# A change to a kernel

A Trainium2 kernel in raw Bass. Each change is traced through the code before it is run; then its result is given, and at the end why.

## The inputs

From the reference program:

~~~python
D_MODEL = 1024
BATCH = 1
SEQ = 256
DEPTH = 2
CHUNK = 64
Q_BLOCK = 128
MEM_LEN = 256
A_HEADS = 8
A_HEAD_DIM = 64
A_LEFT_CHUNKS = 8
A_BAND = (A_LEFT_CHUNKS + 1) * CHUNK
A_REL_MIN = -(CHUNK - 1)
A_REL_MAX = 256
A_REL_SIZE = A_REL_MAX - A_REL_MIN + 1
B_HEADS = 8
B_Q_LORA = 384
B_KV_LORA = 256
B_NOPE = 64
B_ROPE = 32
B_V = 64
ROPE_BASE = 10000.0
C_HEADS = 8
C_HEAD_DIM = 64
N_BRANCHES = 3
BRANCH_WIDTH = 512
A_COLS = 3 * A_HEADS * A_HEAD_DIM
B_COLS = B_Q_LORA + B_KV_LORA + B_ROPE
C_COLS = 3 * C_HEADS * C_HEAD_DIM
GATE_COLS = N_BRANCHES * D_MODEL
IN_COLS = A_COLS + B_COLS + C_COLS + C_HEADS + GATE_COLS
XA_HEADS = 4
XA_HEAD_DIM = 128
FFN_HIDDEN = ((8 * D_MODEL // 3 + 255) // 256) * 256
LN_EPS = 1e-5
RMS_EPS = 1e-6
CTX_LEN = 256
GRID_W = 64
A_WIDTH = 512
A_GROUPS = 4
CHUNK_2 = 128
B_QK_DIM = 64
B_V_DIM = 2 * B_QK_DIM
B_WIDTH = B_HEADS * B_V_DIM
QK_COLS = 2 * B_HEADS * B_QK_DIM
ROPE_THETA = 10000.0
C_WIDTH = 512
CONV_W = 3
N_BRANCH = 3
A_U = 0
def setup_inputs(seed=0):
    out = dict(first_inputs(seed))
    for name, value in second_inputs(seed + 1).items():
        if name != "x":
            out[name + "_2"] = value
    return out
def setup_inputs(seed=0):
    import zlib
    import numpy as np
    out = dict(_drawn_inputs(seed))
    spreads = {}
    factors = {'b_gate': 8.0,
     'b_q_norm': 8.0,
     'b_kv_norm': 8.0,
     'norm1_g_2': 4.497,
     'norm2_g_2': 18.791,
     'sgu_ln_g_2': 49.944,
     'sgu_b_2': 49.648,
     'q_norm_g_2': 29.551,
     'k_norm_g_2': 34.774,
     'lam_q1_2': 3.299,
     'lam_k1_2': 200.0,
     'lam_q2_2': 6.346,
     'lam_k2_2': 200.0,
     'subln_g_2': 200.0,
     'ffn_conv_b_2': 20.447}
    for name, (base, spread) in spreads.items():
        noise = np.random.default_rng([zlib.crc32(name.encode()), seed]).standard_normal(out[name].shape)
        drawn = base * np.exp(spread * noise) if base else spread * noise
        out[name] = __import__('jax').numpy.asarray(drawn.astype(out[name].dtype))
    for name, factor in factors.items():
        out[name] = (out[name] * factor).astype(out[name].dtype)
    return out
~~~

## The kernel

This version passes the check below. Parts that the changes do not touch are left out, as marked.

~~~python
from collections import Counter
from contextlib import ExitStack
import numpy as np
import concourse.bass as bass
from concourse import mybir
F32, F32R, I32, BF16 = mybir.dt.float32, mybir.dt.float32r, mybir.dt.int32, mybir.dt.bfloat16
ALU, ACT, AX = mybir.AluOpType, mybir.ActivationFunctionType, mybir.AxisListType
P, D, T, L = 128, 1024, 256, 2
KD = D // P
CH = 512
SLOTS, RAWS, UNIT = 4, 7, 1024
FFN = 2816
# ... lines 13 to 25 left out
P2 = dict(norm1=0, norm2=8, sgu_g=16, q_g=20, k_g=21, sub_g=22, conv=23, ffn_conv=35, ada_b=211)
NP2 = 259
C1 = dict(ident=0, ones=128, chunk=256, causal=640, invf=1024, sign=1025, quarter=1026, turn=1027, pick=1028)
# ... lines 29 to 33 left out
GATES = 0
BQ, BK, BV, CQ, CK, CV = 24, 32, 40, 44, 48, 52
TMP, LAT, KR, LSQ, FT = 56, 60, 65, 66, 60
# ... lines 37 to 43 stand in the diff
DIFF_BEFORE_V = [1, 2, 1, 1] * (STEPS // 4)
BEFORE_T = [1] * HEADS
BEFORE_V = [2] * 6 + [1] * 18
# ... lines 47 to 171 left out
class Count:
    def __init__(self):
        self.seen = Counter()
    def next(self, sem, n=1, view=""):
        self.seen[(sem.name, view)] += n
        return self.seen[(sem.name, view)]
    def ahead(self, sem, n=1, view=""):
        return self.seen[(sem.name, view)] + n
    def skip(self, sem, n=1, view=""):
# ... lines 181 to 187 left out
def build(nc, a, split, n_first):
    n_units = len(split)
    order = np.cumsum([0] + split).tolist()
    with ExitStack() as ctx:
        def sb(name, words, dt=F32, parts=P):
            return ctx.enter_context(nc.sbuf_tensor(name, [parts, words], dt))
        x = sb("x", KD * T)
        in_hi, in_lo = sb("in_hi", KD * T, F32R), sb("in_lo", KD * T, F32R)
        Z = sb("Z", 72 * T)
        br_hi, br_lo = sb("br_hi", 16 * T, F32R), sb("br_lo", 16 * T, F32R)
        raw = [sb(f"raw{i}", UNIT) for i in range(RAWS)]
        whi = [sb(f"whi{i}", UNIT, F32R) for i in range(SLOTS)]
        wlo = [sb(f"wlo{i}", UNIT, F32R) for i in range(SLOTS)]
        q_st, qk_inv = sb("q_st", 2 * T), sb("qk_inv", 64)
        probs = sb("probs", 4 * CH)
        ytok = sb("ytok", 4 * T)
        c1, c2 = sb("c1", NC1), sb("c2", NC2 + 4)
        rope_t = sb("rope_t", T)
        par1_all, par2_all = sb("par1_all", L * NP1), sb("par2_all", L * NP2)
        mods_all, mod = sb("mods_all", L * 48 * 2), sb("mod", 48)
        mscale = sb("mscale", 16)
        silc, silc_wide = sb("silc", 16), sb("silc_wide", KD * 32)
        small = sb("small", 256)
# ... lines 211 to 216 stand in the diff
            return ctx.enter_context(nc.semaphore(name))
        hi_ready = sem("hi_ready")
        lo_pool = sem("lo_pool")
        units_used = sem("units_used")
        x_ready = sem("x_ready")
        x_hi = sem("x_hi")
        inputs_ready = sem("inputs_ready")
        resid_ready = sem("resid_ready")
        resid2 = sem("resid2")
# ... lines 226 to 231 stand in the diff
        inverse_wide = sem("inverse_wide")
        tiles_done = sem("tiles_done")
        ctx_sq = sem("ctx_sq")
# ... lines 235 to 312 left out
        lin_free = [sem(f"lin_free{i}") for i in range(2)]
        def zt(i, n=1):
            return Z[:, i * T:(i + n) * T]
        def three(ap, n):
            return ap.rearrange("p (n t) -> p n t", n=n)
        def over(ap, n, parts=P):
            return ap.unsqueeze(1).to_broadcast([parts, n, T])
# ... lines 320 to 336 left out
        context = zt(VL, 8)
# ... lines 338 to 355 left out
        def prob(g):
            c = g % 2 * CH
            return (probs[:, c:c + P], probs[:, c + P:c + SW])
        probs_tr = probs[:, 2 * CH:3 * CH]
        mean_out = aux[:, 0, 0:T]
        def square_sums(b):
# ... lines 362 to 373 stand in the diff
            t = Count()
            for dst, src, sem in ((x[:, :], a["x_t"], x_landed), (silc[:, :], a["c_pair"], c_landed), (par2_all[:, :], a["par2"], par_landed),
# ... lines 376 to 378 left out
            for i in range(n_units):
# ... lines 380 to 384 left out
                if i == n_first:
                    sp.dma_start(context, a["ctx_t"]).then_inc(ctx_landed, 16)
# ... lines 387 to 391 left out
        def _(pool):
            for i in range(n_units):
                if split[i]:
                    s = order[i] % SLOTS
                    pool.wait_ge(hi_ready, order[i] + 1)
                    pool.tensor_tensor(wlo[s][:, :], raw[i % RAWS][:, :], whi[s][:, :].bitcast(F32), ALU.subtract).then_inc(lo_pool, 1)
        @block.tensor
        def _(pe):
            t = Count()
            n = [0]
            ident, ones = c1[:, 0:128], c1[:, 128:256]
# ... lines 403 to 414 left out
            def product(out, wh, wl, xh, xl, start, stop):
                pe.matmul(out, wh, xh, start=start, stop=False, skip_group_check=True)
                pe.matmul(out, wh, xl, start=False, stop=False, skip_group_check=True)
                return pe.matmul(out, wl, xh, start=False, stop=stop, skip_group_check=True)
            def feature_units(p, kn=KD, kper=2, base=0, src=None, width=CH, tiles=((0, P), (P, P), (2 * P, P), (3 * P, P)), fresh=(),
                              after=()):
# ... lines 421 to 430 stand in the diff
                                         tile(xh, base + k), tile(xl, base + k), k == 0 and j % 2 == 0, k == kn - 1)
                    mm.then_inc(units_used, 1)
                    if k0 // kper in after:
                        after[k0 // kper]()
                    yield
            def feature_chunk(*args, **kw):
                run(feature_units(*args, **kw))
            def token_product(out, xh, xl, wh, wl, start, stop):
                pe.matmul(out, xh, wh, start=start, stop=False, skip_group_check=True)
                pe.matmul(out, xh, wl, start=False, stop=False, skip_group_check=True)
                return pe.matmul(out, xl, wh, start=False, stop=stop, skip_group_check=True)
            def token_units(p, src=None, after=(), fresh=()):
# ... lines 443 to 452 stand in the diff
                            mm = token_product(lin[:, p, tt * CH:(tt + 1) * CH], xh[:, s], xl[:, s], wh[:, w], wl[:, w],
                                               k == 0, k == KD - 1)
                    mm.then_inc(units_used, 1)
                    if k0 // 2 in after:
                        after[k0 // 2]()
                    yield
            def token_chunk(*args, **kw):
                run(token_units(*args, **kw))
            def wide_unit(out, k, kn, src):
                xh, xl = src
                wh, wl = next_unit()
                for j in range(KD):
# ... lines 465 to 479 left out
            def mixer_out():
                for k in range(KD - 2):
                    if k in (0, KD // 2):
                        pe.wait_ge(inputs_ready, t.next(inputs_ready))
# ... lines 484 to 486 left out
            def mean_quarters(first, last):
                for q in range(first, last):
                    pe.wait_ge(resid_ready, t.next(resid_ready))
                    for k in (2 * q, 2 * q + 1):
                        mm = pe.matmul(mean_out, ones, x[:, k * T:(k + 1) * T], start=(k == 0), stop=(k == KD - 1))
                if last == 4:
                    mm.then_inc(mean_ready, 1)
            def token_sums(tiles, b, squared=sq_ready):
                for q in range(4):
                    pe.wait_ge(squared, t.next(squared))
                    for k in (2 * q, 2 * q + 1):
                        for tt in range(2):
                            mm = pe.matmul(square_sums(b)[:, tt:tt + 1], zt(tiles + k)[:, tt * P:(tt + 1) * P], ones[:, 0:1],
                                           start=(k == 0 and tt == 0), stop=(k == KD - 1), skip_group_check=True)
                mm.then_inc(var_ready, 1)
            def spread_inverse(b):
                pe.wait_ge(inverse_ready, t.next(inverse_ready))
                for tt in range(2):
# ... lines 505 to 511 stand in the diff
                        wh, wl = next_unit()
                        for j in range(KD):
                            mm = product(aux_tile(j), wh[:, j * P:(j + 1) * P],
# ... lines 515 to 521 stand in the diff
                    pe.matmul(aux[:, b, :].rearrange("p (n t) -> p n t", n=8),
                              zero_w[:, 0:1].to_broadcast([P, P]), zero_w[:, :].unsqueeze(1).to_broadcast([P, 8, 64]), start=True, stop=False, skip_group_check=True)
                for i in range(NCH // 2 - 1):
                    feature_chunk(1)
                    down(2 * i % 3)
                    feature_chunk(0)
                    down((2 * i + 1) % 3)
                feature_chunk(1)
                feature_chunk(0)
                down((NCH - 3) % 3)
                down((NCH - 2) % 3)
                pe.wait_ge(hid_lo, t.next(hid_lo))
                for h in range(2):
                    last_blocks(aux_tile, (NCH - 1) % 3 * 2, h, (br_hi, br_lo))
# ... lines 536 to 542 left out
            def modulation_units(p, middle=None, o=0):
                if o == 0:
                    pe.wait_ge(lin_free[p], t.next(lin_free[p]))
# ... lines 546 to 569 left out
            def transposes(g):
                p = prob(g)
                pe.wait_ge(mod_row, t.next(mod_row))
                pe.wait_ge(mod_added, t.ahead(mod_added, g))
# ... lines 574 to 578 left out
            def values(g):
# ... lines 580 to 582 left out
                if g % 2 == 0 and g:
                    pe.wait_ge(y_lo_done, t.ahead(y_lo_done, g // 2))
# ... lines 585 to 588 left out
                pe.matmul(aux[r:r + 64, 3, P:T], v[:, CH + h * 64:CH + (h + 1) * 64], probs_tr[:, T:T + P],
                          start=False, stop=True, skip_group_check=True).then_inc(pv_done, 1)
            def latent_means():
                pe.wait_ge(sq_ready, t.next(sq_ready))
# ... lines 593 to 596 left out
            def forget_queries():
                pe.wait_ge(f_sum, t.next(f_sum))
                pe.wait_ge(lin_free[0], t.next(lin_free[0]))
# ... lines 600 to 603 left out
            def forget_keys(part):
                pe.wait_ge(lin_free[0], t.next(lin_free[0]))
# ... lines 606 to 609 left out
            def first_fill():
# ... lines 611 to 619 left out
                for u in range(3):
                    wh, wl = next_unit()
                    for s in range(2):
                        p, k = divmod(2 * u + s, 3)
                        if k == 0:
                            pe.wait_ge(lin_free[p], t.next(lin_free[p]))
# ... lines 626 to 631 left out
                pe.wait_ge(lin_free[0], t.next(lin_free[0]))
# ... lines 633 to 641 left out
                pe.wait_ge(lin_free[1], t.next(lin_free[1]))
# ... lines 643 to 654 left out
                for i, (kind, n, d) in enumerate(LATE):
                    if kind == "gate":
                        yield from feature_units((i + 1) % 2, after={1: lambda: forget_keys(1)} if i == 0 else ())
                    else:
                        if d == 0:
                            pe.wait_ge(y_lo_done, t.ahead(y_lo_done, 4 * n + 4))
# ... lines 661 to 674 left out
            def memory_values(h):
                if h:
                    pe.wait_ge(y_lo_done, t.ahead(y_lo_done, h))
# ... lines 678 to 688 left out
            def first_layer(l):
# ... lines 690 to 711 left out
                pe.wait_ge(inputs_ready, t.next(inputs_ready))
# ... lines 713 to 735 left out
                pe.wait_ge(lin_free[0], t.next(lin_free[0]))
                pe.wait_ge(lin_free[1], t.next(lin_free[1]))
# ... lines 738 to 745 left out
                after = {1: norm_columns}
# ... lines 747 to 751 left out
            def norm_with_modulation():
# ... lines 753 to 758 left out
                token_sums(LNSQ, 1)
# ... lines 760 to 762 left out
            def norm_columns():
                pe.wait_ge(mod_row, t.next(mod_row, 2))
                for i in range(2):
                    for j in range(4):
                        mm = pe.matmul(lin[:, 1, i * CH + 2 * j:i * CH + 2 * j + 2], ytok[:, i * CH + j * P:i * CH + (j + 1) * P],
                                       c1[:, C1["pick"]:C1["pick"] + 2], start=True, stop=True)
# ... lines 769 to 780 stand in the diff
                    pe.wait_ge(free, t.ahead(free))
                if t.ahead(qk_done, 0):
                    pe.wait_ge(qk_done, t.ahead(qk_done, 0))
# ... lines 784 to 809 left out
            def diff_values(n, kts):
                h, tt = divmod(n, 2)
                if tt == 0 and t.ahead(yb_taken, 0):
                    pe.wait_ge(yb_taken, t.ahead(yb_taken, 0))
# ... lines 814 to 839 left out
            def second_layer(kts, rotate, start, stored=False):
                def first_scores():
                    pe.wait_ge(qk_done, t.ahead(qk_done, 0))
                    if stored:
                        pe.wait_ge(kv_landed, t.next(kv_landed, 32))
                    diff_scores(0, kts)
                start()
                token_chunk(1)
                token_chunk(0, after={2: spatial_mix})
                for c in range(4):
                    token_chunk((c + 1) % 2, after={2: lambda: qk_transposes(c, ya_ready if c == 1 else None)})
                token_chunk(1, after={1: first_scores})
                fill = second_fill()
                for n in range(STEPS):
                    advance(fill, DIFF_BEFORE_T[n])
                    diff_transposes(n, kts)
                    if n + 1 < STEPS:
                        diff_scores(n + 1, kts)
                    advance(fill, DIFF_BEFORE_V[n])
                    diff_values(n, kts)
                feature_chunk(1, after={3: branch_transposes})
                feature_chunk(0)
                pe.wait_ge(yb_ready, t.next(yb_ready, 2))
                feature_chunk(1, base=4, src=(br_hi, br_lo))
# ... lines 864 to 870 stand in the diff
            pe.wait_ge(silu_ready, t.next(silu_ready))
            for l in range(L):
# ... lines 873 to 890 stand in the diff
            n = [0]
            def hi_part():
                i = n[0]
                n[0] += 1
                if i < n_units and split[i]:
                    s = order[i]
                    act.wait_ge(landed[i % RAWS], 16 * (i // RAWS + 1))
                    act.wait_ge(units_used, s + 1)
                    act.activation(whi[s % SLOTS][:, :], raw[i % RAWS][:, :], ACT.Copy).then_inc(hi_ready, 1)
            def hi_parts(count):
                for _ in range(count):
                    hi_part()
# ... lines 903 to 908 left out
            def evacuate(p, count, dst, src=None, func=ACT.Copy, scale=1.0):
                hi_parts(count)
                units_done()
                act.activation(dst, lin[:, p, :] if src is None else src, func, scale=scale).then_inc(lin_free[p], 1)
            def input_hi(dst, src):
                act.wait_ge(x_ready, t.next(x_ready))
                act.activation(dst, src, ACT.Copy).then_inc(x_hi, 1)
            def root(dst, src, done, scale, e):
                act.activation(dst, src, ACT.Sqrt, bias=eps[0:dst.shape[0], e:e + 1], scale=scale).then_inc(done, 1)
# ... lines 918 to 920 left out
            def quarter_hi(q, src):
                input_hi(in_hi[:, quarter(q)], src)
            def squares(first, last):
                for q in range(first, last):
                    act.wait_ge(centred, t.next(centred))
                    act.activation(zt(LNSQ + 2 * q, 2), x[:, quarter(q)], ACT.Square).then_inc(sq_ready, 1)
            def norm_root(b, e):
                act.wait_ge(var_ready, t.next(var_ready))
                root(token_std, square_sums(b), std_ready, 1.0, e)
            def latent_square(q):
                act.activation(zt(MG + 2 * q, 2), x[:, quarter(q)], ACT.Square).then_inc(sq_ready, 1)
# ... lines 932 to 948 left out
            def gate_units(p, br, d):
# ... lines 950 to 955 left out
                i.then_inc(lin_free[p], 1)
                act.drain().then_inc(gate_ready, 1)
                yield
            def first_fill():
# ... lines 960 to 971 left out
                act.activation(zt(LSQ, 5), zt(LAT, 5), ACT.Square).then_inc(sq_ready, 1)
# ... lines 973 to 989 left out
                act.activation(e, e, ACT.Ln, bias=eps[0:NH, 2:3]).then_inc(f_log, 1)
# ... lines 991 to 993 left out
                act.activation(zt(BQ, 4)[0:64], lin[0:64, 0, :], ACT.Copy, scale=96 ** -0.5).then_inc(lin_free[0], 1)
# ... lines 995 to 997 left out
                act.activation(zt(BQ + 4, 4)[0:64], lin[0:64, 1, :], ACT.Copy, scale=96 ** -0.5).then_inc(lin_free[1], 1)
# ... lines 999 to 1008 left out
                act.activation(out[0:64, 1:8:2], keys[64:128], ACT.Copy).then_inc(lin_free[1], 1)
# ... lines 1010 to 1025 left out
            def modulation_column(l, g):
                m = l * 96 + 2 * g
                act.activation(mods_all[:, m:m + 2], aux[:, 2, SW:SW + 2], ACT.Identity,
                               bias=par2_all[:, l * NP2 + P2["ada_b"] + g:l * NP2 + P2["ada_b"] + g + 1]).then_inc(mod_added, 1)
            def first_layer(l):
# ... lines 1031 to 1055 left out
                act.activation(br_hi[:, 0:8 * T], zt(MEM, 8), ACT.Copy).then_inc(x_hi, 1)
# ... lines 1057 to 1071 left out
                for q in range(4):
                    if last:
                        act.activation(zt(MG + 2 * q, 2), context[:, quarter(q)], ACT.Square).then_inc(ctx_sq, 1)
# ... lines 1075 to 1117 left out
            def ffn(conv, context_norm=False):
                def hidden(j, units):
                    p, b = j % 2, j % 3
                    hi_parts(units)
                    if conv:
                        act.wait_ge(conv_out, t.next(conv_out))
                        src = zt(GB + 4 * p, 2)
                    else:
                        units_done()
                        src = lin[:, p, 0:CH]
                    base = GB if conv else 0
                    act.activation(zt(base + 8 + 2 * p, 2), src, ACT.Silu).then_inc(glu_ready, 1)
                    act.wait_ge(hid_f32, t.next(hid_f32))
                    act.activation(br_hi[:, b * CH:(b + 1) * CH], zt(base + 12 + 2 * p, 2), ACT.Copy).then_inc(hid_hi, 1)
                hidden(0, 4)
                for i in range(NCH // 2 - 1):
                    hidden(2 * i + 1, 4)
                    hidden(2 * i + 2, 6)
# ... lines 1136 to 1158 stand in the diff
                hi_parts(2)
                if last:
                    last()
                hi_part()
# ... lines 1163 to 1165 left out
                act.activation(probs[:, 0:2 * CH], lin[:, p, :], ACT.Square).then_inc(qk_sq, 1)
# ... lines 1167 to 1180 left out
            def gates_out(p, dst):
                units_done()
                act.activation(dst, lin[:, p, :], ACT.Sigmoid).then_inc(lin_free[p], 1)
                act.drain().then_inc(gate_ready, 1)
            def second_fill():
# ... lines 1186 to 1191 left out
                for i in range(4):
# ... lines 1193 to 1197 left out
                    hi_part()
# ... lines 1199 to 1201 left out
            def second_layer(l, x, kts, rotate, normed=None):
                act.dma_start(zt(S2, 2), a["sgu_w"][l * P:(l + 1) * P, :]).then_inc(sgu_landed, 16)
                act.dma_start(zt(S2 + 2, 2), a["sgu_b"][l:l + 1, :].to_broadcast([P, CH])).then_inc(sgu_landed, 16)
                act.dma_start(zt(S2 + 4, 2), a["lam"][l:l + 1, :].to_broadcast([P, CH])).then_inc(sgu_landed, 16)
                if rotate and l == 1:
                    act.dma_start(zt(K2, 16).rearrange("p (n s t) -> p n s t", n=8, s=2)[:, :, 1],
# ... lines 1208 to 1214 stand in the diff
                def value_std():
                    act.wait_ge(v_stats, t.next(v_stats))
                    root(small[:, 12:14], small[:, 41:44:2], v_std, 1.0, 1)
# ... lines 1218 to 1223 left out
                hi_part()
# ... lines 1225 to 1246 left out
                act.activation(small[:, 176:192], small[:, 160:176], ACT.Sqrt, scale=2.0 ** -16).then_inc(yb_std, 1)
# ... lines 1248 to 1253 left out
                hi_parts(4)
                gates_out(0, zt(GB + 4, 4))
                hi_parts(4)
# ... lines 1257 to 1264 stand in the diff
                act.sem_inc(lin_free[p], 1)
            act.wait_ge(c_landed, t.next(c_landed, 16))
            act.activation(silc[:, :], silc[:, :], ACT.Silu)
# ... lines 1268 to 1272 left out
            act.dma_start(ytok[:, 0:T].bitcast(I32), a["positions"].to_broadcast([P, T])).then_inc(pos_landed, 16)
            halves_hi(x)
            hi_parts(SLOTS)
            act.wait_ge(rope_ang, t.next(rope_ang))
            act.activation(rope_t[64:128, :], probs[64:128, 0:T], ACT.Sin).then_inc(rope_sin, 1)
            for l in range(L):
# ... lines 1279 to 1285 stand in the diff
            hi_part()
            latent_square(1)
            qk_roots()
            hi_part()
            latent_square(2)
            hi_part()
            qk_out(3, False, 0)
            latent_square(3)
# ... lines 1294 to 1304 stand in the diff
                          zt(K2, 16).rearrange("p (n s t) -> p n s t", n=8, s=2)[:, :, 0]).then_inc(kv_sent, 16)
            act.wait_ge(kv_copied, 1)
            act.dma_start(a["kv_store"][:, 8 * T:16 * T], zt(VL, 8)).then_inc(kv_sent, 16)
            second_layer(0, x, 4, True)
            second_layer(1, x, 4, True, True)
        @block.vector
        def _(dve):
# ... lines 1312 to 1314 left out
            def copy(dst, src):
                return dve.tensor_scalar(dst, src, 1.0, None, ALU.mult)
            def tt_(dst, a0, b0, op):
                return dve.tensor_tensor(dst, a0, b0, op)
# ... lines 1319 to 1337 left out
            def input_lo(dst, src, hi):
                dve.wait_ge(x_hi, t.next(x_hi))
                tt_(dst, src, hi.bitcast(F32), ALU.subtract).then_inc(inputs_ready, 1)
            def half_lo(h, src):
                input_lo(in_lo[:, half(h)], src[:, half(h)], in_hi[:, half(h)])
            def split_halves(src, scale=None, shift=None):
                for h in range(2):
# ... lines 1345 to 1351 left out
                    settle().then_inc(x_ready, 1)
# ... lines 1353 to 1365 left out
            def centre():
                dve.wait_ge(mean_ready, t.next(mean_ready))
                for q in range(4):
                    tt_(three(x[:, quarter(q)], 2), three(x[:, quarter(q)], 2), over(mean_out, 2), ALU.subtract).then_inc(centred, 1)
# ... lines 1370 to 1372 left out
            def quarter_lo(q, src):
                input_lo(in_lo[:, quarter(q)], src, in_hi[:, quarter(q)])
            def scale_shift(name, l, split=True):
                dve.wait_ge(inverse_wide, t.next(inverse_wide))
                for q in range(4):
# ... lines 1378 to 1384 left out
                    if split:
                        settle().then_inc(x_ready, 1)
# ... lines 1387 to 1389 left out
            def modulation_bias(l, c, p):
                dve.wait_ge(mod_trans, t.next(mod_trans))
                rows = l * 96 + c * 8
                tt_(mods_all[:, rows:rows + 8].rearrange("p (t s) -> p t s", s=2),
                    lin[:, p, CH:CH + 8].rearrange("p (t s) -> p t s", s=2),
                    par2("ada_b", l, 4 * c, 4).unsqueeze(2).to_broadcast([P, 4, 2]), ALU.add).then_inc(lin_free[p], 1)
# ... lines 1396 to 1399 left out
            def lowest(g):
# ... lines 1401 to 1407 left out
                copy(mod_rows(g), aux[:, g % 2, SW:CH]).then_inc(mod_row, 1)
# ... lines 1409 to 1416 left out
            def output_lo(tile):
                dve.wait_ge(y_hi, t.next(y_hi))
                s = slice(tile * T, (tile + 1) * T)
                tt_(br_lo[:, s], aux[:, 3, 0:T], br_hi[:, s].bitcast(F32), ALU.subtract).then_inc(y_lo_done, 1)
            def latent_norm(l):
# ... lines 1422 to 1429 left out
                i.then_inc(lin_free[0], 1)
                settle().then_inc(x_ready, 1)
            def latent_lo():
                dve.wait_ge(x_hi, t.next(x_hi))
                s = slice(LATB * T, (LATB + 5) * T)
                tt_(br_lo[:, s], zt(LAT, 5), br_hi[:, s].bitcast(F32), ALU.subtract).then_inc(lat_lo, 1)
# ... lines 1436 to 1450 left out
            def forget_sum():
                dve.wait_ge(f_log, t.next(f_log))
                settle()
                dve.tensor_tensor_scan(zt(TMP + 3)[0:NH], zt(TMP + 1)[0:NH], zt(TMP + 2)[0:NH], 0.0, ALU.add, ALU.subtract).then_inc(f_sum, 1)
# ... lines 1455 to 1459 left out
            def forget_queries():
                dve.wait_ge(f_query, t.next(f_query))
                copy(small[:, 112:128], lin[:, 0, 0:16]).then_inc(lin_free[0], 1)
                settle()
            def forget_tiles(part):
# ... lines 1465 to 1473 left out
                i.then_inc(lin_free[0], 1)
# ... lines 1475 to 1518 left out
            def gated_branch(br, d, p, done):
# ... lines 1520 to 1523 left out
                tt_(gate, gate, lin[:, p, :], ALU.mult).then_inc(lin_free[p], 1)
            def first_layer(l):
                copy(gb[:, :], par1("b_gate", l, 0, 24)).then_inc(gate_bias, 1)
# ... lines 1527 to 1546 left out
                tt_(zt(GATES + 12, 4), zt(GATES + 12, 4), lin[:, 0, :], ALU.mult).then_inc(lin_free[0], 1)
# ... lines 1548 to 1550 left out
                for d in range(2):
                    out = merged[:, half(d)]
                    chunk_done(2)
                    tt_(out, zt(GATES + 16 + 4 * d, 4), lin[:, 1 - d, :], ALU.mult).then_inc(lin_free[1 - d], 1)
                    settle()
                    tt_(out, out, two[:, half(d)], ALU.add)
                    settle().then_inc(x_ready, 1)
# ... lines 1558 to 1574 left out
                if last:
# ... lines 1576 to 1579 left out
                    copy(ctx_scale, inverse_out(0)).then_inc(ctx_inverse, 1)
# ... lines 1581 to 1584 left out
            def norm_with_modulation(l, name, chunks, split=True):
# ... lines 1586 to 1591 left out
                for i, c in enumerate(chunks):
                    rows = l * 96 + c * 8
# ... lines 1594 to 1596 left out
                last.then_inc(lin_free[1], 1)
# ... lines 1598 to 1636 left out
            def context_quarter(q):
# ... lines 1638 to 1642 left out
                settle().then_inc(x_ready, 1)
            def ffn(l, conv, context_norm=False):
                def hidden(j, count):
                    p, b = j % 2, j % 3
                    if conv:
# ... lines 1648 to 1661 left out
                        last.then_inc(lin_free[p], 1)
# ... lines 1663 to 1673 left out
                    else:
                        settle().then_inc(lin_free[p], 1)
                    dve.wait_ge(hid_hi, t.next(hid_hi))
                    tt_(br_lo[:, b * CH:(b + 1) * CH], h, br_hi[:, b * CH:(b + 1) * CH].bitcast(F32),
                        ALU.subtract).then_inc(hid_lo, 1)
# ... lines 1679 to 1688 left out
                if context_norm:
                    for q in range(4):
                        quarter_lo(q, ctx_scaled[:, quarter(q)])
            def layer_params(l, stream):
                dve.wait_ge(mod_added, L * HEADS)
                copy(mod[:, :], mods_all[:, :].rearrange("p (t s) -> p t s", s=2)[:, l * 48:(l + 1) * 48, stream])
                if stream == 1:
                    dve.tensor_scalar(qk_gain[:, 0:1], par2("q_g", l), 64 ** -0.5, None, ALU.mult)
                    copy(qk_gain[:, 1:2], par2("k_g", l))
                settle()
                for i, (sc, g) in enumerate(((8, "norm1"), (32, "norm2"))):
                    dve.scalar_tensor_tensor(mscale[:, 8 * i:8 * i + 8], mod[:, sc:sc + 8], 1.0, par2(g, l, 0, 8), ALU.add, ALU.mult)
                settle()
            def psum_lo(h, p):
                input_lo(in_lo[:, half(h)], lin[:, p, :], in_hi[:, half(h)])
# ... lines 1704 to 1728 stand in the diff
                return ap[:, tt * CH:(tt + 1) * CH].rearrange("p (n s d) -> p n s d", s=2, d=32)[:, :, s]
            def over_maps(ap, n):
                return ap.unsqueeze(1).to_broadcast([P, 8, n])
# ... lines 1732 to 1740 left out
            def qk_chunk(c, rotate, between=None):
# ... lines 1742 to 1747 left out
                dve.tensor_reduce(qk_squares, probs[:, 0:2 * CH].rearrange("p (n d) -> p n d", d=64), AX.X, ALU.add).then_inc(qk_ss, 1)
                if t.next(qk_done) > 2:
                    dve.wait_ge(qk_done, t.ahead(qk_done, -2))
                if rotate:
# ... lines 1752 to 1756 left out
                    i.then_inc(lin_free[p], 1)
# ... lines 1758 to 1765 left out
                elif c > 1:
                    tt_(y.rearrange("p (n d) -> p n d", d=64), z.rearrange("p (n d) -> p n d", d=64), scale, ALU.mult).then_inc(lin_free[p], 1)
                elif not rotate:
                    copy(y, z).then_inc(lin_free[p], 1)
                settle().then_inc(qk_turned, 1)
            def conv_taps(l, tap):
                for k in range(4):
                    o, u, w = zt(S2 + 4 + k), lin_tile(1, k), par2("conv", l, 4 * (1, 0, 2)[tap] + k)
# ... lines 1774 to 1779 left out
                if tap == 2:
                    i.then_inc(lin_free[1], 1)
                settle()
            def second_fill(l):
# ... lines 1784 to 1798 left out
                settle().then_inc(x_ready, 1)
                yield
                for i in range(4):
# ... lines 1802 to 1804 left out
                    if i == 0:
                        dve.wait_ge(x_hi, t.next(x_hi))
                        s = slice(12 * T, 16 * T)
                        tt_(br_lo[:, s], lin[:, 0, :], br_hi[:, s].bitcast(F32), ALU.subtract).then_inc(lin_free[0], 1)
# ... lines 1809 to 1816 left out
                    if i < 2:
                        tt_(out, lin[:, 0, :], gate, ALU.mult).then_inc(lin_free[0], 1)
                    else:
                        tt_(lin[:, 0, :], lin[:, 0, :], gate, ALU.mult)
                        settle()
                        tt_(out, lin[:, 0, :], out, ALU.add).then_inc(lin_free[0], 1)
                    settle()
                    yield
            def diff_heads(l, kts):
# ... lines 1826 to 1832 left out
                def combine(n):
# ... lines 1834 to 1841 left out
                    dve.scalar_tensor_tensor(p, aux[:, 1, 0:kts * P], ratio[:, 1:2], p, ALU.mult, ALU.add).then_inc(probs_ready, 1)
# ... lines 1843 to 1863 left out
            def second_layer(l, x, kts, rotate):
# ... lines 1865 to 1870 left out
                dve.tensor_reduce(small[:, 16:18], three(probs[:, 0:P], 2), AX.X, ALU.add).then_inc(lam_sum, 1)
# ... lines 1872 to 1896 left out
                settle().then_inc(x_ready, 1)
                def gating_lo():
                    dve.wait_ge(x_hi, t.next(x_hi))
                    tt_(br_lo[:, 0:4 * T], wide_aux(0), br_hi[:, 0:4 * T].bitcast(F32), ALU.subtract).then_inc(ya_ready, 1)
# ... lines 1901 to 1916 left out
                dve.tensor_scalar(var, var, 2.0 ** 10 / P, RMS_EPS, ALU.mult, ALU.add).then_inc(yb_sum, 1)
# ... lines 1918 to 1928 left out
                for h in range(2):
                    o = slice((4 + 4 * h) * T, (8 + 4 * h) * T)
                    dve.wait_ge(yb_hi, t.next(yb_hi))
                    dve.scalar_tensor_tensor(br_lo[:, o], wide_aux(h), small[:, 20:21], br_hi[:, o].bitcast(F32),
                                             ALU.mult, ALU.subtract).then_inc(yb_ready, 1)
                lo_parts(4)
                for d in range(2):
# ... lines 1936 to 1940 left out
                    tt_(lin[:, p, :], lin[:, p, :], zt(MG + 4 * d, 4), ALU.add)
                    settle().then_inc(x_ready, 1)
                    psum_lo(d, p)
# ... lines 1944 to 1949 stand in the diff
            dve.memset(eps[:, 0:1], LN_EPS)
# ... lines 1951 to 1956 stand in the diff
            dve.wait_ge(const_landed, t.next(const_landed, 32))
            dve.wait_ge(x_landed, t.next(x_landed, 16))
# ... lines 1959 to 1961 left out
            rows = slice(64, 128)
            ang, turns, r = probs[rows, T:2 * T], probs[rows, 2 * T:3 * T], probs[rows, 0:T]
            column = {name: c1[rows, C1[name]:C1[name] + 1] for name in ("invf", "sign", "quarter", "turn")}
            dve.tensor_copy(ang, ytok[rows, 0:T].bitcast(I32))
# ... lines 1966 to 1971 left out
            dve.tensor_scalar(turns, ang, 1 / pi2, column["quarter"], ALU.mult, ALU.add)
# ... lines 1973 to 1977 left out
            dve.scalar_tensor_tensor(r, turns, -parts[0], ang, ALU.mult, ALU.add)
            settle()
            for c in parts[1:]:
                dve.scalar_tensor_tensor(r, turns, -c, r, ALU.mult, ALU.add)
                settle()
            dve.tensor_scalar(r, r, column["turn"], 3.1415925, ALU.add, ALU.min)
# ... lines 1984 to 1986 left out
            dve.tensor_scalar(rope_t[rows, :], rope_t[rows, :], column["sign"], None, ALU.mult)
            settle()
            for l in range(L):
# ... lines 1990 to 1995 stand in the diff
                lo_parts(4)
                qk_chunk(k, False)
            layer_params(0, 0)
            rms_modulate(x, 0, 0)
# ... lines 2000 to 2005 stand in the diff
            settle().then_inc(out_ready, 1)
def tiles(v):
# ... lines 2008 to 2040 left out
def kernel(**inputs):
# ... lines 2042 to 2051 left out
    conv = tiles(v["conv_w_2"]).transpose(0, 2, 1, 3).reshape(L, P, 12)
# ... lines 2053 to 2070 left out
    args = {n: nc.dram_tensor(f"in_{n}", w.shape, mybir.dt.from_np(w.dtype), kind="ExternalInput").ap()
            for n, w in data.items()}
    args["out"] = nc.dram_tensor("out_x", (P, KD * T), F32, kind="ExternalOutput").ap()
    args["kv_store"] = nc.dram_tensor("kv_store", (P, 16 * T), F32, kind="Internal").ap()
# ... lines 2075 to 2078 left out
~~~

## The check

Each version is built for the chip and then run in the instruction-level simulator with its race detector on. The run must end, and the outputs must be finite and agree with the reference within bounds. A version can fail by a data race, a semaphore race, a deadlock, NaN or inf, wrong values, a read of memory that it has not written, or a refusal by the build. The simulator fills memory that was never written with NaN and refuses most reads of bytes that still belong to an earlier tile.

## Change 1, to the kernel above

~~~diff
--- before.py
+++ after.py
@@ -37,7 +37,8 @@
 MERGED, MEM = 40, 48
 XK, XV, XQ, LNSQ = 0, 4, 8, 16
 LATB = 11
-HALVES, QUARTERS = (0, 4), (0, 2, 4, 6)
+HALVES, QUARTERS, TILES = (0, 4), (0, 2, 4, 6), tuple(range(8))
+PARTS = (0, 1), (2, 3), (4, 5), (6,), (7,)
 Q2, K2, VL, VC, YB, MG, GB, S2 = 0, 8, 24, 32, 40, 48, 56, 64
 STEPS = 2 * NH
 DIFF_BEFORE_T = [1] * STEPS
@@ -211,6 +212,7 @@
         eps = sb("eps", 4)
         gb = sb("gb", 24)
         zero_w = sb("zero_w", 64, BF16)
+        share = sb("share", 1)
         lin = ctx.enter_context(nc.psum_tensor("lin", [P, 2, 2 * CH], F32))
         aux = ctx.enter_context(nc.psum_tensor("aux", [P, 4, CH], F32))
         def sem(name):
@@ -226,6 +228,8 @@
         mean_ready = sem("mean_ready")
         centred = sem("centred")
         sq_ready = sem("sq_ready")
+        shares_done = sem("shares_done")
+        shares_ready = sem("shares_ready")
         var_ready = sem("var_ready")
         std_ready = sem("std_ready")
         inverse_ready = sem("inverse_ready")
@@ -362,12 +366,15 @@
             return aux[:, b, CH - 2:CH]
         def inverse_out(b):
             return aux[:, b, 0:T]
+        shares, share_copy = aux[:, 0, T:2 * T], probs[:, 0:T]
         token_std, token_inverse = small[:, 48:50], small[:, 50:52]
         ctx_scale, ctx_scaled = q_st[:, 0:T], zt(MERGED, 8)
         def quarter(q):
             return slice(q * CH, (q + 1) * CH)
         def scaled(q):
             return aux[:, 2 + q % 2, :]
+        def scaled_tile(k):
+            return aux[:, (2, 3, 1)[k % 3], 0:T]
         block = ctx.enter_context(nc.Block())
         @block.sync
         def _(sp):
@@ -421,10 +428,10 @@
                 xh, xl = src or (in_hi, in_lo)
                 pe.wait_ge(lin_free[p], t.next(lin_free[p]))
                 for k0 in range(0, kn, kper):
-                    if k0 in fresh:
-                        pe.wait_ge(inputs_ready, t.next(inputs_ready))
                     wh, wl = next_unit()
                     for k in range(k0, k0 + kper):
+                        if k in fresh:
+                            pe.wait_ge(inputs_ready, t.next(inputs_ready))
                         for j, (c, w) in enumerate(tiles):
                             c += (k - k0) * width
                             mm = product(lin[0:w, p, j * T:(j + 1) * T], wh[:, c:c + w], wl[:, c:c + w],
@@ -443,10 +450,10 @@
                 xh, xl = src or (in_hi, in_lo)
                 pe.wait_ge(lin_free[p], t.next(lin_free[p]))
                 for k0 in range(0, KD, 2):
-                    if k0 in fresh:
-                        pe.wait_ge(inputs_ready, t.next(inputs_ready))
                     wh, wl = next_unit()
                     for k in range(k0, k0 + 2):
+                        if k in fresh:
+                            pe.wait_ge(inputs_ready, t.next(inputs_ready))
                         w = slice((k - k0) * CH, (k - k0 + 1) * CH)
                         for tt in range(2):
                             s = slice(k * T + tt * P, k * T + (tt + 1) * P)
@@ -505,7 +512,7 @@
                     mm = pe.matmul(inverse_out(b)[:, tt * P:(tt + 1) * P], token_inverse[:, tt:tt + 1].to_broadcast([P, P]), ident,
                                    start=True, stop=True)
                 mm.then_inc(inverse_wide, 1)
-            def ffn(after=(), context_norm=False):
+            def ffn(after=(), context_norm=False, fresh=QUARTERS):
                 def down(hp):
                     pe.wait_ge(hid_lo, t.next(hid_lo))
                     for k in range(2):
@@ -515,7 +522,7 @@
                                          wl[:, j * P:(j + 1) * P], tile(br_hi, 2 * hp + k), tile(br_lo, 2 * hp + k),
                                          False, False)
                         mm.then_inc(units_used, 1)
-                feature_chunk(0, fresh=QUARTERS, after=after)
+                feature_chunk(0, fresh=fresh, after=after)
                 if context_norm:
                     pe.wait_ge(ctx_inverse, t.next(ctx_inverse))
                 for b in range(4):
@@ -769,12 +776,28 @@
                 mm.then_inc(mod_trans, 1)
             def keep_busy(count):
                 for _ in range(count):
-                    pe.matmul(aux[:, 1, :].rearrange("p (n t) -> p n t", n=8), zero_w[:, 0:1].to_broadcast([P, P]),
+                    pe.matmul(lin[:, 0, 0:CH].rearrange("p (n t) -> p n t", n=8), zero_w[:, 0:1].to_broadcast([P, P]),
                               zero_w[:, :].unsqueeze(1).to_broadcast([P, 8, 64]), start=True, stop=True, skip_group_check=True)
             def rms():
-                token_sums(MG, 0)
+                for tiles in PARTS[:-1]:
+                    pe.wait_ge(sq_ready, t.next(sq_ready))
+                    for k in tiles:
+                        rows = slice(32 * (k % 4), 32 * (k % 4) + 32)
+                        mm = pe.matmul(shares[rows, :], ones[:, 0:32], zt(MG + k), start=(k < 4), stop=(k >= 3), skip_group_check=True)
+                mm.then_inc(shares_done, 1)
+                pe.wait_ge(sq_ready, t.next(sq_ready))
+                for tt in range(2):
+                    pe.matmul(square_sums(1)[:, tt:tt + 1], zt(MG + 7)[:, tt * P:(tt + 1) * P], ones[:, 0:1],
+                              start=(tt == 0), stop=False, skip_group_check=True)
+                pe.wait_ge(shares_ready, t.next(shares_ready))
+                for tt in range(2):
+                    mm = pe.matmul(square_sums(1)[:, tt:tt + 1], share_copy[:, tt * P:(tt + 1) * P], share[:, :],
+                                   start=False, stop=True, skip_group_check=True)
+                mm.then_inc(var_ready, 1)
+                pe.wait_ge(lin_free[0], t.ahead(lin_free[0]))
+                keep_busy(2)
                 spread_inverse(0)
-                keep_busy(10)
+                keep_busy(3)
             def qk_transposes(c, free=None):
                 pe.wait_ge(qk_turned, t.next(qk_turned))
                 if free:
@@ -864,7 +887,7 @@
                 feature_chunk(0, base=4, src=(br_hi, br_lo))
                 mixer_out()
                 rms()
-                ffn()
+                ffn(fresh=TILES)
             pe.sem_inc(units_used, SLOTS)
             pe.wait_ge(setup_done, t.next(setup_done))
             pe.wait_ge(const_landed, t.next(const_landed, 32))
@@ -873,18 +896,18 @@
                 first_layer(l)
             def normed_chunk():
                 rms()
-                feature_chunk(0, fresh=QUARTERS)
+                feature_chunk(0, fresh=TILES)
             def latent_sums():
                 pe.wait_ge(qk_done, t.ahead(qk_done, 0))
                 token_sums(MG, 0)
             second_layer(2, False, lambda: feature_chunk(0, fresh=QUARTERS, after={1: norm_columns}))
             rms()
-            token_chunk(0, fresh=QUARTERS)
+            token_chunk(0, fresh=TILES)
             token_chunk(1, after={2: lambda: qk_transposes(2)})
             token_chunk(0, after={2: lambda: qk_transposes(3), 3: latent_sums})
             token_chunk(1, after={0: lambda: spread_inverse(0)})
             for l in range(L):
-                second_layer(4, True, normed_chunk if l else lambda: feature_chunk(0, fresh=QUARTERS), l == 1)
+                second_layer(4, True, normed_chunk if l else lambda: feature_chunk(0, fresh=TILES), l == 1)
         @block.scalar
         def _(act):
             t = Count()
@@ -1136,23 +1159,27 @@
                     hi_parts(2)
                 hidden(NCH - 2, 4)
                 hidden(NCH - 1, 4)
+                if conv:
+                    act.preload_act_table(ACT.Sqrt)
                 for q in range(4):
                     if context_norm:
                         quarter_hi(q, ctx_scaled[:, quarter(q)])
                     hi_part()
-            def rms(x, fresh=False, then=None):
-                act.preload_act_table(ACT.Sqrt)
-                for q in range(4):
-                    if fresh:
-                        if q == 2:
-                            hi_part()
-                        act.wait_ge(resid2, t.next(resid2))
-                    act.activation(zt(MG + 2 * q, 2), x[:, quarter(q)], ACT.Square).then_inc(sq_ready, 1)
-                norm_root(0, 1)
+            def modulated_hi(shift, k):
+                act.wait_ge(x_ready, t.next(x_ready))
+                act.activation(in_hi[:, k * T:(k + 1) * T], scaled_tile(k), ACT.Identity, bias=mod[:, shift + k:shift + k + 1]).then_inc(x_hi, 1)
+            def rms(x, shift, then=None):
+                for tiles in PARTS:
+                    act.wait_ge(resid2, t.next(resid2, len(tiles)))
+                    s = slice(tiles[0] * T, (tiles[-1] + 1) * T)
+                    act.activation(zt(MG + tiles[0], len(tiles)), x[:, s], ACT.Square).then_inc(sq_ready, 1)
+                norm_root(1, 1)
+                for k in range(KD):
+                    modulated_hi(shift, k)
+                    if k == 3:
+                        hi_part()
                 if then:
                     act.preload_act_table(then)
-                for q in range(4):
-                    quarter_hi(q, scaled(q))
             def qk_chunk(p, roots, last=None, end=None):
                 hi_part()
                 roots()
@@ -1208,7 +1235,7 @@
                                   a["kv_store"][:, 0:8 * T].rearrange("p (n t) -> p n t", n=8)).then_inc(kv_landed, 16)
                     act.dma_start(zt(VC, 8), a["kv_store"][:, 8 * T:16 * T]).then_inc(kv_landed, 16)
                 if normed is not None:
-                    rms(x, normed, ACT.Gelu_apprx_tanh)
+                    rms(x, 0, ACT.Gelu_apprx_tanh)
                 evacuate(0, 4, zt(GB, 4), func=ACT.Gelu_apprx_tanh)
                 evacuate(1, 4, zt(GB + 4, 4), func=ACT.Gelu_apprx_tanh)
                 act.drain().then_inc(gelu_ready, 1)
@@ -1257,8 +1284,9 @@
                 input_hi(in_hi[:, half(0)], lin[:, 1, :])
                 hi_parts(4)
                 input_hi(in_hi[:, half(1)], lin[:, 0, :])
+                act.preload_act_table(ACT.Sqrt)
                 hi_parts(7)
-                rms(x, True, ACT.Silu)
+                rms(x, 24, ACT.Silu)
                 ffn(True)
                 hi_parts(1)
             for p in range(2):
@@ -1279,7 +1307,7 @@
                 first_layer(l)
             act.preload_act_table(ACT.Gelu_apprx_tanh)
             second_layer(0, context, 2, False)
-            rms(context, True)
+            rms(context, 0)
             qk_chunk(0, lambda: None)
             latent_square(0)
             qk_chunk(1, qk_roots, lambda: qk_out(2, False, 0))
@@ -1294,11 +1322,13 @@
             evacuate(0, 1, zt(VL, 4))
             norm_root(0, 1)
             act.preload_act_table(ACT.Gelu_apprx_tanh)
-            for q in range(3):
-                hi_part()
-                quarter_hi(q, scaled(q))
+            for k in range(6):
+                if k % 2 == 0:
+                    hi_part()
+                modulated_hi(0, k)
             evacuate(1, 1, zt(VL + 4, 4))
-            quarter_hi(3, scaled(3))
+            modulated_hi(0, 6)
+            modulated_hi(0, 7)
             act.drain().then_inc(kv_copied, 1)
             act.wait_ge(qk_done, 6)
             act.dma_start(a["kv_store"][:, 0:8 * T].rearrange("p (n t) -> p n t", n=8),
@@ -1704,25 +1734,29 @@
             def rms_modulate(x, i, shift):
                 inverse_std()
                 dve.wait_ge(inverse_wide, t.next(inverse_wide))
-                for q in range(4):
-                    tt_(three(scaled(q), 2), three(x[:, quarter(q)], 2), over(inverse_out(0), 2), ALU.mult)
-                    settle()
-                    if q:
-                        quarter_lo(q - 1, scaled(q - 1))
-                    for k in (2 * q, 2 * q + 1):
-                        u = scaled(q)[:, k % 2 * T:(k % 2 + 1) * T]
-                        dve.tensor_scalar(u, u, mscale[:, 8 * i + k:8 * i + k + 1], mod[:, shift + k:shift + k + 1], ALU.mult, ALU.add)
-                    settle().then_inc(x_ready, 1)
-                quarter_lo(3, scaled(3))
-                settle()
+                for k in range(KD + 1):
+                    if k < KD:
+                        if k > 2:
+                            settle()
+                        dve.scalar_tensor_tensor(scaled_tile(k), x[:, k * T:(k + 1) * T], mscale[:, 8 * i + k:8 * i + k + 1], inverse_out(0),
+                                                 ALU.mult, ALU.mult).then_inc(x_ready, 1)
+                    if k:
+                        o = slice((k - 1) * T, k * T)
+                        dve.wait_ge(x_hi, t.next(x_hi))
+                        dve.scalar_tensor_tensor(in_lo[:, o], scaled_tile(k - 1), mod[:, shift + k - 1:shift + k], in_hi[:, o].bitcast(F32),
+                                                 ALU.add, ALU.subtract).then_inc(inputs_ready, 1)
+                settle()
+            def copy_shares():
+                dve.wait_ge(shares_done, t.next(shares_done))
+                copy(share_copy, shares).then_inc(shares_ready, 1)
             def gated_residual(x, gate):
                 for h in range(2):
                     for q in quarters_done(2 * h):
                         for k in (2 * q, 2 * q + 1):
                             xs = x[:, k * T:(k + 1) * T]
                             dve.scalar_tensor_tensor(xs, aux[:, k // 2, (k % 2) * T:(k % 2 + 1) * T], mod[:, gate + k:gate + k + 1], xs,
-                                                     ALU.mult, ALU.add)
-                        settle().then_inc(resid2, 1)
+                                                     ALU.mult, ALU.add).then_inc(resid2, 1)
+                settle()
             def maps(ap, tt):
                 return ap[:, tt * CH:(tt + 1) * CH].rearrange("p (n d) -> p n d", d=64)
             def part(ap, tt, s):
@@ -1944,6 +1978,7 @@
                     settle().then_inc(lin_free[p], 1)
                 lo_parts(6)
                 gated_residual(x, 16)
+                copy_shares()
                 rms_modulate(x, 1, 24)
                 ffn(l, True)
                 gated_residual(x, 40)
@@ -1951,6 +1986,7 @@
             dve.memset(eps[:, 1:2], RMS_EPS)
             dve.memset(eps[:, 2:4], 1.0)
             dve.memset(zero_w[:, :], 0.0)
+            dve.memset(share[:, :], 1.0 / 32)
             dve.memset(silc_wide[:, :], 0.0)
             settle().then_inc(setup_done, 1)
             dve.wait_ge(par_landed, t.next(par_landed, 32))
@@ -1990,6 +2026,7 @@
                 first_layer(l)
             t.skip(pv_done, L * (HEADS + 4))
             second_layer(0, context, 2, False)
+            copy_shares()
             layer_params(1, 1)
             rms_modulate(context, 0, 0)
             for k in (2, 3):
@@ -2000,6 +2037,7 @@
             lo_parts(8)
             dve.wait_ge(kv_copied, 1)
             second_layer(0, x, 4, True)
+            copy_shares()
             layer_params(1, 0)
             rms_modulate(x, 0, 0)
             second_layer(1, x, 4, True)
~~~

### Trace

1. The diff, hunk by hunk.
 - Constants: `TILES` = 0..7; `PARTS` = (0,1),(2,3),(4,5),(6,),(7,).
 - Allocation: `share` (SBUF [128,1]); semaphores `shares_done`, `shares_ready`; `shares` = aux bank 0 columns 256:512; `share_copy` = `probs[:, 0:T]`; `scaled_tile(k)` = aux bank 2, 3 or 1, columns 0:256.
 - `feature_units`, `token_units`: the `inputs_ready` wait is tested per k, after `next_unit()`.
 - PE `ffn`: a `fresh` argument. `keep_busy` moves from aux bank 1 to lin bank 0. `rms` is rewritten. Callers use `TILES`.
 - ACT: table preloads move; `modulated_hi` and `rms` work per tile; the latent loop covers k 0..5, then 6 and 7.
 - DVE: `rms_modulate` per tile, `copy_shares` added, `resid2` per tile, a memset of `share`.

2. `resid2` counts. `gated_residual` now gives 8 increments per call. ACT takes `t.next(resid2, len(tiles))`, 2+2+2+1+1 = 8. Calls run in the order context 16, context 40, x0 16, x0 40, x1 16, with five ACT `rms` calls: context 24, `rms(context, 0)`, x0 24, normed x1, x1 24. The sixth batch, at the last gate 40, has no waiter. At the first part the wait is base+2, so tiles 0 and 1 have completed; at the last it is base+8. Each increment sits on the DVE instruction that writes its tile. Closed.

3. `sq_ready`, `shares_done`, `shares_ready`. ACT gives five `sq_ready` per `rms`; PE takes four in `PARTS[:-1]` and one more. PE runs `rms` three times in `second_layer`, once after context and once in `normed_chunk`: five. `copy_shares` runs three times inside DVE `second_layer` and twice outside: five. The latent path keeps `latent_square` at four against `token_sums`. Closed.

4. Arithmetic of the shares. For k = 0..3, `rows` is 0:32, 32:64, 64:96, 96:128 with `start=True`; k = 4, 5, 6 add to the first three quadrants. Is one quadrant's sum cleared by the next start? The Trainium skill's PSUM page says `first_mm` clears the bits over the bank times the written quadrants only, so k = 1 leaves quadrant 0 alone. Each of 32 rows holds the same sum, `share` is 1/32, and the matmul over 128 partitions adds four quadrants once. Tile 7 enters by `ones[:, 0:1]`. All eight tiles are counted once, with the same `ones` factor as before.

5. The bank 1 accumulation. tt=0 starts and clears all four quadrants; tt=1 has `start=False` in another column and finds its bit clear, so it overwrites. The `share` matmuls then add. No other PE write to aux bank 1 falls between. `norm_root(1, 1)` reads `square_sums(1)`, the same place.

6. Operands. Is an output at partition 96 with 32 columns legal? The TensorE page lists column tiles at 0/32/64/96, and M is 32. All operands are F32 in SBUF. `scalar_tensor_tensor(scaled_tile(k), x..., mscale..., inverse_out(0))` has one PSUM tensor input and an fp32 PSUM output; the `in_lo` form also has one. `share` is set before `setup_done`, which PE waits on. Whether the builder wants more for start partition 96 is not visible.

7. Aux bank sharing. PE writes bank 0 for the shares after `sq_ready`, which follows `resid2` for k = 0, 1; the residual then reads banks 1 to 3. Bank 1 is written only after the fifth `sq_ready`, when all eight residual reads are finished. `copy_shares` reads bank 0 while PE is at bank 1; `spread_inverse(0)` writes bank 0 only after PE has passed `shares_ready`. No collision.

8. `probs[:, 0:T]`. Does an earlier PE read survive? `shares_done` rides on a later matmul, and matmuls complete in program order. The next writers shown, ACT's square in `qk_chunk`, DVE's lambda work and the next `copy_shares`, come after `var_ready` or `inverse_wide`, hence after PE read `share_copy`. All 128 rows are written by k = 0..3 first.

9. `rms_modulate` rotation. k=0: bank 2 is written. k=1: bank 3 is written, then DVE waits `x_hi` for tile 0 and forms `in_lo` 0. k=3: `settle()`, then bank 2 again; DVE has already waited `x_hi` for tiles 0 and 1, and `in_lo` 0 is drained. k=8: only tile 7's low part. DVE reads tile k-1 after its own write reached ACT through `x_ready` and came back by `x_hi`. ACT may read tile k while DVE reads k-1: different banks. `mod` is settled in `layer_params` before the first `x_ready`. DVE adds 8 to `x_ready` and to `inputs_ready`; six `rms_modulate` calls meet six PE `TILES` uses (ffn 3, token 1, feature 2) and six sets of eight `modulated_hi`.

10. Waiting per k. For `QUARTERS` the tests k = 0, 2, 4, 6 give the same four waits; only the order with `next_unit()` swaps, and both had to pass anyway.

11. The moved `hi_part`. It stood before the third quarter's square and now follows `modulated_hi(shift, 3)`. Could PE need that unit to finish the residual? An `ffn` uses 11·4 + 20 + 2 = 66 units. ACT converts 64 in `ffn`, one by `hi_parts(1)` and one in the next `rms`. `hi_parts(SLOTS)` prefills four, and the `i < n_units` guard fits a lead of four. From a lead of four, 69 units are converted before the next `rms`, against 66 needed. The moved one needs units already used. The next chunk has three units ready and gets its fourth once tile 3's high part is out; its first three need only tiles up to 5, and ACT keeps advancing. No cycle.

12. The new wait `lin_free[0], t.ahead(lin_free[0])` before `keep_busy`. The next chunk after every `rms` is chunk 0, which waits for the same count. After the mixer, `settle().then_inc(lin_free[p], 1)` precedes `gated_residual`; after `ffn` the last hidden chunk (j=10, p=0) is released before the residual. The release never depends on `rms`, and the dummy writes hit a free lin bank that the next chunk restarts.

13. The latent path overwrites `in_hi` while `token_chunk(1)` still reads it. Before tiles 0,1 a `hi_part` waits for `units_used`, which with four slots means unit 0 of that chunk; before 4,5, unit 2; `evacuate(1, 1, ...)` covers tiles 6,7. The protection per pair is unchanged. Bank 1 there: `latent_sums` first waits for all `qk_done`, so transposes are evacuated; the transpose lines themselves are left out.

14. After `ffn`'s first chunk PE clears all four aux banks. It has by then waited for eight `inputs_ready`, the last following every read of `scaled_tile` and `inverse_out(0)`. The preloads leave only Copy, Square and Identity before or after the root.

15. No fault is found. The riskiest access is `scaled_tile` in bank 1, closed by `keep_busy` moving to lin and by the `x_hi` wait two tiles back. What remains open is the builder's view of a start at partition 96. The forecast is a pass.

Verdict before the run: it passes the check (chance of passing: 77 in 100).

### Result

The version passed the check. It also gave the right result on a Trainium2 chip.

## Why change 1 passed

A near version failed with a data race:

~~~text
RaceCondition: Single-core race (core 0)
WRITE(aux) without proper synchronization with prior op READ(aux) which is DVE instruction #995, but this WRITE is only synchronized with DVE instructions through #994.
[cut]
~~~

From that version to this one:

~~~diff
--- before.py
+++ after.py
@@ -1737,4 +1737,6 @@
                 for k in range(KD + 1):
                     if k < KD:
+                        if k > 2:
+                            settle()
                         dve.scalar_tensor_tensor(scaled_tile(k), x[:, k * T:(k + 1) * T], mscale[:, 8 * i + k:8 * i + k + 1], inverse_out(0),
                                                  ALU.mult, ALU.mult).then_inc(x_ready, 1)
~~~

The place most likely to break is the three-bank rotation `(2, 3, 1)[k % 3]`. At iteration k, DVE overwrites the bank that held tile k-3, which its own `in_lo` instruction for tile k-3 read in iteration k-2.

The waits already passed do not cover that read. The latest is `x_hi` for tile k-2. It follows ACT's wait on `x_ready`, which sits on DVE's write of `scaled_tile(k-2)`. That write is issued just before the `in_lo` instruction for tile k-3. So `x_hi` proves ACT's reads and DVE's work up to that write, and stops one instruction short.

`if k > 2: settle()` supplies the missing order; the body of `settle` is left out. The near version lacks only those two lines. Its message fits: a write to aux races with a read by `DVE instruction #995` and is synchronized only `through #994`. Likely #994 is the write of `scaled_tile(k-2)` and #995 the `in_lo` read of tile k-3; the message does not name the tiles.

The rule, that a later DVE write needs an explicit order after an earlier DVE read of the same bytes, comes from the message. The Vector page measures stale data only for read-after-write. The near version on a chip: not run.

The trace in hindsight. Step 9 decided it: "k=3: `settle()`, then bank 2 again ... `in_lo` 0 is drained".

Step 15 is false where it says the bank 1 access is closed "by the `x_hi` wait two tiles back". That wait reaches only DVE's write of `scaled_tile(k-2)`, one instruction before the `in_lo` read at risk; `settle()` closes it, in all three banks.

The other counts hold on recount: 8 `resid2` per call, five `rms`, six `rms_modulate`, 64 conversions in `ffn`. Step 11's last 2 of 66 units rest on the left-out `last_blocks`; steps 8, 12 and 13 also lean partly on left-out lines. The pass settles the doubt about the output at partition 96.

To carry over. When a DVE loop rotates PSUM buffers, check separately what orders each overwrite after DVE's own earlier read: a semaphore returned by ACT proves DVE progress only up to the instruction that signalled ACT.
